# Dilated-attention score masking moved from TensorE to VectorE, with the mix-phase step order, mask constants and SBUF layout adjusted to suit

A Trainium2 kernel in raw Bass, reviewed for correctness before it was run.

## The reference

~~~python
import jax, jax.numpy as jnp
from jax import lax
import numpy as np
D_MODEL = 1024
BATCH = 1
SEQ = 512
DEPTH = 1
HEAD_DIM = 64
SB_HEADS = 8
DIL_GROUPS = ((128, 1), (512, 4), (2048, 16))
DIL_KV_HEADS = 4
DIL_Q_HEADS = DIL_KV_HEADS * len(DIL_GROUPS)
D_FF = 2816
ROPE_THETA = 10000.0
RMS_EPS = 1e-6
Q_BLOCK = 128
SB_W = SB_HEADS * HEAD_DIM
DQ_W = DIL_Q_HEADS * HEAD_DIM
DKV_W = DIL_KV_HEADS * HEAD_DIM
IN_SIZES = (SB_W, SB_W, SB_W, DQ_W, DKV_W, DKV_W, 2 * D_MODEL)
IN_WIDTH = SB_W * 3 + DQ_W + 2 * DKV_W + 2 * D_MODEL
kernel_name = "hybrid_stickbreak_dilated_macaron"
def rmsnorm(x, g):
    xf = x.astype(jnp.float32)
    y = xf * lax.rsqrt(jnp.mean(xf * xf, axis=-1, keepdims=True) + RMS_EPS)
    return (y * g.astype(jnp.float32)).astype(x.dtype)
def swiglu(h, w1, w3, w2):
    return (jax.nn.silu(h @ w1) * (h @ w3)) @ w2
def split_heads(t, n):
    b, s, _ = t.shape
    return t.reshape(b, s, n, HEAD_DIM).transpose(0, 2, 1, 3)
def merge_heads(t):
    b, h, s, dh = t.shape
    return t.transpose(0, 2, 1, 3).reshape(b, s, h * dh)
def rope(t):
    s, dh = t.shape[2], t.shape[3]
    half = dh // 2
    inv_freq = ROPE_THETA ** (-jnp.arange(half, dtype=jnp.float32) / half)
    ang = jnp.arange(s, dtype=jnp.float32)[:, None] * inv_freq[None, :]
    cos, sin = jnp.cos(ang), jnp.sin(ang)
    tf = t.astype(jnp.float32)
    t1, t2 = tf[..., :half], tf[..., half:]
    out = jnp.concatenate([t1 * cos - t2 * sin, t2 * cos + t1 * sin], axis=-1)
    return out.astype(t.dtype)
def stick_breaking_attention(q, k, v):
    s_len = q.shape[2]
    scale = HEAD_DIM ** -0.5
    outs = []
    for i in range(s_len // Q_BLOCK):
        t0, end = i * Q_BLOCK, (i + 1) * Q_BLOCK
        qb, kb, vb = q[:, :, t0:end], k[:, :, :end], v[:, :, :end]
        z = jnp.einsum('bhqd,bhkd->bhqk', qb, kb).astype(jnp.float32) * scale
        t_pos = t0 + jnp.arange(Q_BLOCK)[:, None]
        s_pos = jnp.arange(end)[None, :]
        strict = s_pos < t_pos
        log_not = jnp.where(strict, jax.nn.log_sigmoid(-z), 0.0)
        between = lax.cumsum(log_not, axis=3, reverse=True) - log_not
        a = jnp.where(strict, jnp.exp(jax.nn.log_sigmoid(z) + between), 0.0)
        outs.append(jnp.einsum('bhqk,bhkd->bhqd', a.astype(vb.dtype), vb))
    return jnp.concatenate(outs, axis=2)
def dilated_window_attention(q, k, v):
    b, _, s_len, dh = q.shape
    n_groups = len(DIL_GROUPS)
    nb = s_len // Q_BLOCK
    scale = HEAD_DIM ** -0.5
    qg = q.reshape(b, n_groups, DIL_KV_HEADS, nb, Q_BLOCK, dh).transpose(3, 1, 0, 2, 4, 5)
    def block(args):
        qblk, t0 = args
        t_pos = t0 + jnp.arange(Q_BLOCK)
        outs, lses = [], []
        for g, (window, dil) in enumerate(DIL_GROUPS):
            m = jnp.arange(window // dil + 1)
            idx = t_pos[:, None] - dil * m[None, :]
            valid = idx >= 0
            idx = jnp.maximum(idx, 0)
            kg = jnp.take(k, idx, axis=2)
            vg = jnp.take(v, idx, axis=2)
            sc = jnp.einsum('bhqd,bhqmd->bhqm', qblk[g], kg).astype(jnp.float32) * scale
            sc = jnp.where(valid, sc, -jnp.inf)
            mx = jnp.max(sc, axis=-1, keepdims=True)
            e = jnp.exp(sc - mx)
            den = jnp.sum(e, axis=-1, keepdims=True)
            p = e / den
            outs.append(jnp.einsum('bhqm,bhqmd->bhqd', p.astype(vg.dtype), vg).astype(jnp.float32))
            lses.append(mx + jnp.log(den))
        alpha = jax.nn.softmax(jnp.stack(lses), axis=0)
        return jnp.sum(alpha * jnp.stack(outs), axis=0).astype(v.dtype)
    t0s = jnp.arange(nb, dtype=jnp.int32) * Q_BLOCK
    o = lax.map(block, (qg, t0s))
    return o.transpose(1, 2, 0, 3, 4).reshape(b, DIL_KV_HEADS, s_len, dh)
def setup_inputs(seed: int = 0) -> dict:
    key = jax.random.key(seed)
    ks = jax.random.split(key, 20)
    def w(k, shape, fan_in):
        return jax.random.normal(k, shape, jnp.float32) * fan_in ** -0.5
    def gain(k, shape):
        return 1.0 + 0.05 * jax.random.normal(k, shape, jnp.float32)
    L = DEPTH
    return {
        "x": jax.random.normal(ks[0], (BATCH, SEQ, D_MODEL), jnp.float32),
        "g_ffn1": gain(ks[1], (L, D_MODEL)),
        "w1_a": w(ks[2], (L, D_MODEL, D_FF), D_MODEL),
        "w3_a": w(ks[3], (L, D_MODEL, D_FF), D_MODEL),
        "w2_a": w(ks[4], (L, D_FF, D_MODEL), D_FF),
        "g_mix": gain(ks[5], (L, D_MODEL)),
        "w_in": w(ks[6], (L, D_MODEL, IN_WIDTH), D_MODEL),
        "b_gate": 0.01 * jax.random.normal(ks[7], (L, 2 * D_MODEL), jnp.float32),
        "w_sb_out": w(ks[8], (L, SB_W, D_MODEL), SB_W),
        "w_dil_out": w(ks[9], (L, DKV_W, D_MODEL), DKV_W),
        "w_o": w(ks[10], (L, D_MODEL, D_MODEL), D_MODEL),
        "g_ffn2": gain(ks[11], (L, D_MODEL)),
        "w1_b": w(ks[12], (L, D_MODEL, D_FF), D_MODEL),
        "w3_b": w(ks[13], (L, D_MODEL, D_FF), D_MODEL),
        "w2_b": w(ks[14], (L, D_FF, D_MODEL), D_FF),
        "g_final": gain(ks[15], (D_MODEL,)),
    }
def reference(x, g_ffn1, w1_a, w3_a, w2_a, g_mix, w_in, b_gate, w_sb_out, w_dil_out, w_o,
              g_ffn2, w1_b, w3_b, w2_b, g_final):
    split_points = [int(p) for p in np.cumsum(IN_SIZES)[:-1]]
    for l in range(DEPTH):
        h = rmsnorm(x, g_ffn1[l])
        x = x + 0.5 * swiglu(h, w1_a[l], w3_a[l], w2_a[l])
        h = rmsnorm(x, g_mix[l])
        proj = h @ w_in[l]
        q_sb, k_sb, v_sb, q_dl, k_dl, v_dl, gate_pre = jnp.split(proj, split_points, axis=-1)
        gates = jax.nn.sigmoid(gate_pre + b_gate[l])
        g_sb, g_dl = gates[..., :D_MODEL], gates[..., D_MODEL:]
        y_sb = stick_breaking_attention(split_heads(q_sb, SB_HEADS), split_heads(k_sb, SB_HEADS),
                                        split_heads(v_sb, SB_HEADS))
        y_sb = merge_heads(y_sb) @ w_sb_out[l]
        y_dl = dilated_window_attention(rope(split_heads(q_dl, DIL_Q_HEADS)),
                                        rope(split_heads(k_dl, DIL_KV_HEADS)),
                                        split_heads(v_dl, DIL_KV_HEADS))
        y_dl = merge_heads(y_dl) @ w_dil_out[l]
        x = x + (g_sb * y_sb + g_dl * y_dl) @ w_o[l]
        h = rmsnorm(x, g_ffn2[l])
        x = x + 0.5 * swiglu(h, w1_b[l], w3_b[l], w2_b[l])
    return rmsnorm(x, g_final)
_drawn_inputs = setup_inputs
def setup_inputs(seed=0):
    import zlib
    import numpy as np
    out = dict(_drawn_inputs(seed))
    spreads = {}
    factors = {'b_gate': 31.981, 'g_ffn2': 3.006}
    for name, (base, spread) in spreads.items():
        noise = np.random.default_rng([zlib.crc32(name.encode()), seed]).standard_normal(out[name].shape)
        drawn = base * np.exp(spread * noise) if base else spread * noise
        out[name] = __import__('jax').numpy.asarray(drawn.astype(out[name].dtype))
    for name, factor in factors.items():
        out[name] = (out[name] * factor).astype(out[name].dtype)
    return out
~~~

## The kernel before

This version passed the check below.

Parts that the change does not touch are left out, as marked.

~~~python
from contextlib import ExitStack
import numpy as np
import concourse.bass as bass
from concourse import mybir
P = 128
SEQ = 512
D = 1024
KD = D // P
FF = 2816
NF = FF // P
CHUNKS = ((0, 8), (8, 8), (16, 6))
HD = 64
SB_PAIRS = 4
DL_PAIRS = 2
NG = 3
DIL = 4
BLK = SEQ // P
EPS = 1e-6
NEG = -1e30
RING = 4
Q = 3
QW = Q * P
HALF = SEQ // 2
PLAIN = (5, 4)
MIX_ORDER = ([("k", 0, 0), ("q", 0, 0), ("v", 0, 0), ("k", 1, 0), ("q", 1, 0), ("v", 1, 0),
              ("rk", 0, 0), ("k", 2, 0), ("q", 2, 0), ("v", 2, 0), ("rq", 0, 0), ("rq", 0, 1),
              ("k", 3, 0), ("q", 3, 0), ("v", 3, 0), ("rq", 0, 2), ("rv", 0, 0)]
             + [("rk", 1, 0)] + [("rq", 1, g) for g in range(NG)] + [("rv", 1, 0)])
FFN_A = 0
MIX = 2 * NF + len(CHUNKS) * KD
MIX_UNITS = len(MIX_ORDER)
GATE = MIX + MIX_UNITS
END = GATE + 2 * KD
WO = END + 2 * KD
FFN_B = WO + KD
UNITS = FFN_B + 2 * NF + len(CHUNKS) * KD
SB_FILL = ((3, 1), (1, 1), (3, 2), (2, 2), (3, 2), (2, 2), (1, 2), (1, 1))
DL_FILL = (2,) * 16
START_STEPS = ([(kind, k) for k in range(KD // 2) for kind in ("x", "slice")]
               + [("w", 0), ("sq", 0), ("sq", 1)] + [("x", k) for k in range(KD // 2, KD)]
               + [("sq", 2), ("w", 1), ("sq", 3), ("sq", 4), ("w", 2), ("sq", 5), ("sq", 6), ("w", 3), ("sq", 7)])
WARM = 9
OUT_POOL = (0, 1)
GATE_COLS = ((0, 1024), (1024, 512))
END_COLS = ((0, 1024), (1024, 256))
SB_BANKS = (((1, 0), (3, 384)), ((2, 0),), ((0, 0),))
SB_WIDTH = (512, 256, 512)
SB_AT = (0, 512, 768)
def chunk_base(base, c):
    return base + sum(2 * n + KD for _, n in CHUNKS[:c])
def unit_width(u):
    for base in (FFN_A, FFN_B):
# ... lines 53 to 66 left out
def mix_schedule():
    s = []
    halves = [(half, u) for u in range(MIX, END)
              for half in (("Us",) if u >= GATE and (u - GATE) % 2 else ("Ua", "Ub"))]
    def fill(n):
        for _ in range(n):
            half, u = halves.pop(0)
            s.append((half, u))
            if MIX < u <= GATE and half == ("Ub" if MIX_ORDER[u - 1 - MIX][0] in ("rq", "rk") else "Ua"):
                s.append(("fin", u - 1))
            if half == "Ub" and u >= GATE:
                s.append(("gate", u))
            if half == "Us":
                s.append(("merge", u))
    fill(2)
    s.append(("norm", 1))
    fill(5)
    s.append(("scores", 0))
    for h in range(2 * SB_PAIRS):
        fill(SB_FILL[h][0])
        if h:
            s.append(("y", h - 1))
        s.append(("suffix", h))
        if h:
            s.append(("ysplit", h - 1))
        fill(SB_FILL[h][1])
        s.append(("scores", h + 1) if h + 1 < 2 * SB_PAIRS else ("dscores", (0, 0)))
        s.append(("pv", h))
    blocks = [(j, r) for j in range(2 * DL_PAIRS) for r in range(DIL)]
    for n, (j, r) in enumerate(blocks):
        s.append(("dadd", (j, r)))
        fill(DL_FILL[n] - 1)
        if n == 0:
            s.append(("y", 2 * SB_PAIRS - 1))
        if n == 1:
            s.append(("ysplit", 2 * SB_PAIRS - 1))
        if n + 1 < len(blocks):
            s.append(("dscores", blocks[n + 1]))
        fill(1)
        if r == 0 and j:
            s.append(("dpv", j - 1))
        s.append(("dturn", (j, r)))
        s.append(("dlo", (j, r)))
        if r == 0 and j:
            s.append(("dy", j - 1))
        if r == 1 and j:
            s.append(("dysplit", j - 1))
    fill(len(halves))
    s.append(("dpv", 2 * DL_PAIRS - 1))
    s.append(("dy", 2 * DL_PAIRS - 1))
    s.append(("dysplit", 2 * DL_PAIRS - 1))
    return s
MIX_STEPS = mix_schedule()
FINS = [w for kind, w in MIX_STEPS if kind == "fin"]
# ... lines 121 to 126 left out
KEYS = [u for u in FINS if mix_kind(u)[0] in ("k", "rk")]
ROPES = [u for u in FINS if mix_kind(u)[0] in ("rq", "rk")]
TURNED = [u for u in FINS if mix_kind(u)[0] in ("v", "rv")]
def build(nc, A, out):
    F32, F32R, BF16 = mybir.dt.float32, mybir.dt.float32r, mybir.dt.bfloat16
    ALU, ACT, AX = mybir.AluOpType, mybir.ActivationFunctionType, mybir.AxisListType
    ctx = ExitStack()
    with ctx:
        def sb(name, shape, dt=F32, where=ctx):
            return where.enter_context(nc.sbuf_tensor(name, shape, dt))
        def sem(name):
            return ctx.enter_context(nc.semaphore(name))
# ... lines 139 to 141 left out
        w_raw = sb("w_raw", [P, RING, KD * P])
        w_hi = sb("w_hi", [P, RING, KD * P], F32R)
        w_lo = sb("w_lo", [P, RING, KD * P], F32R)
        rstd = sb("rstd", [P, SEQ])
        gains = sb("gains", [P, 4, KD])
        bias = sb("bias", [P, 2, KD])
        hbias = sb("hbias", [P, 2, KD])
        ones = sb("ones", [P, P])
        cos = sb("cos", [P, SEQ])
        sin = sb("sin", [P, SEQ])
        identf = sb("identf", [P, P])
        tri = sb("tri", [P, P], F32R)
        negones = sb("negones", [P, P], F32R)
        identb = sb("identb", [P, P], BF16)
        mask_sb = sb("mask_sb", [P, P], BF16)
        mask_g0 = sb("mask_g0", [P, DIL, SEQ], BF16)
        mask_g12 = sb("mask_g12", [P, 2 * P], BF16)
        rope2 = sb("rope2", [P, 2, SEQ])
        roped = sb("roped", [P, SEQ])
        ysum = sb("ysum", [P, SEQ])
        stats = sb("stats", [P, 2, 4])
        col = sb("col", [P, BLK])
        mean = roped
        scale_col = col[:]
        with ExitStack() as ffn:
            ssum = sb("ssum", [P, SEQ], F32, ffn)
            sq = sb("sq", [P, 2, SEQ], F32, ffn)
            hid_hi = sb("hid_hi", [P, 8, SEQ], F32R, ffn)
            hid_lo = sb("hid_lo", [P, 8, SEQ], F32R, ffn)
            gate = sb("gate", [P, 2, SEQ], F32, ffn)
            up = sb("up", [P, 2, SEQ], F32, ffn)
            prod = sb("prod", [P, 2, SEQ], F32, ffn)
# ... lines 174 to 183 left out
        with ExitStack() as mix:
# ... lines 185 to 188 left out
            with ExitStack() as att:
# ... lines 190 to 196 left out
                    sk2 = sb("sk2", [P, 2, 2, SEQ], F32R, s)
                    sk_lo = sb("sk_lo", [P, 2, 2, SEQ], F32R, s)
                pT_hi = sb("pT_hi", [P, DIL, SEQ], F32R, att)
                pT_lo = sb("pT_lo", [P, DIL, SEQ], F32R, att)
                prob = sb("prob", [P, 2, 6 * P], F32, att)
                dq2, dk2, dk_lo, dv = ([None, None] for _ in range(4))
                def dl_buffers(jp, where):
                    dq2[jp] = sb(f"dq2_{jp}", [P, 2, NG, SEQ], F32R, where)
                    dk2[jp] = sb(f"dk2_{jp}", [P, 2, SEQ], F32R, where)
                    dk_lo[jp] = sb(f"dk_lo{jp}", [P, 2, SEQ], F32R, where)
                    dv[jp] = sb(f"dv{jp}", [P, DIL, 2 * P], F32R, where)
                dl_buffers(1, att)
                with ExitStack() as s:
                    unused_start = sb("unused_start", [P, 256], F32, s)
                    dl_buffers(0, s)
                unused = sb("unused", [P, 3976], F32, att)
                gsb_tiles = sb("gsb_tiles", [P, KD, SEQ], F32, att)
            with ExitStack() as end:
                mg_hi = sb("mg_hi", [P, KD, SEQ], F32R, end)
                mg_lo = sb("mg_lo", [P, KD, SEQ], F32R, end)
                gdl = sb("gdl", [P, 2, SEQ], F32, end)
                part = sb("part", [P, 2, SEQ], F32, end)
        acc_pair = [ctx.enter_context(nc.psum_tensor(f"acc_pair{i}", [P, 2 * SEQ], F32)) for i in range(RING // 2)]
        acc = [acc_pair[i // 2][:, i % 2 * SEQ:(i % 2 + 1) * SEQ] for i in range(RING)]
        pair_bank = ctx.enter_context(nc.psum_tensor("pair_bank", [P, 2 * SEQ], F32))
        bank = [pair_bank[:, 0:SEQ], pair_bank[:, SEQ:2 * SEQ]]
        bank += [ctx.enter_context(nc.psum_tensor(f"bank{i}", [P, SEQ], F32))[:] for i in (2, 3)]
        x_loaded = [sem(f"x_loaded{k}") for k in range(KD)]
        const_loaded = sem("const_loaded")
        w_loaded = [sem(f"w_loaded{i}") for i in range(RING)]
        slice_loaded = [sem(f"slice_loaded{i}") for i in range(KD // 2)]
# ... lines 228 to 289 left out
        ys_done = sem("ys_done")
        ds_done = sem("ds_done")
        max_step = sem("max_step")
        p_done = sem("p_done")
        p_step = sem("p_step")
        p_scaled = sem("p_scaled")
        pt_turned = sem("pt_turned")
        pt_hi_done = sem("pt_hi_done")
        pt_split = sem("pt_split")
        gate_done = sem("gate_done")
        merge_step = sem("merge_step")
        mg_hi_done = sem("mg_hi_done")
        mg_lo_done = sem("mg_lo_done")
        y_ready = sem("y_ready")
        out_stored = sem("out_stored")
        N_CONST = 9
        def gsb(m):
            return gsb_tiles[:, KD - 1 - m, :]
        def wait_lo(engine, u0, i):
            engine.wait_ge(wlo_done, 4 * i + (u0 + 1))
        def head_rows(h):
            return slice(HD * (h % 2), HD * (h % 2) + HD)
        def stacked(w, head):
            what, pair, g = mix_kind(w)
            if what == "q":
                return sq2[:, pair % 2, head, :]
            if what == "k":
                return sk2[:, pair % 2, head, :]
            return dq2[pair][:, head, g, :] if what == "rq" else dk2[pair][:, head, :]
        def v_parts(t):
            v = t.rearrange("p b (x c) -> p b x c", c=HD)
# ... lines 321 to 340 left out
        def _(sp):
# ... lines 342 to 351 left out
                    for j in range(RING if first and c == 0 else 0, 2 * n):
                        load(u + j, 0, w13[2 * f0 + j])
                    u += 2 * n
                    for m in range(KD):
                        load(u + m, 0, w2[m, :, f0 * P:(f0 + n) * P])
            for kind, n in START_STEPS:
                if kind == "x":
                    sp.dma_start(x[:, n, :], A["xT"][:, n, :]).then_inc(x_loaded[n], 16)
                    if n == 0:
                        sp.dma_start(gains[:], A["gains"]).then_inc(gains_loaded, 16)
                elif kind == "slice":
                    sp.dma_start(w_raw[:, :, slice_cols(n)], A["wfirst"][n]).then_inc(slice_loaded[n], 16)
                elif kind == "w":
                    sp.dma_start(w_raw[:, n, late_half], A["w13a"][n, :, late_half]).then_inc(w_loaded[n], 16)
            for t, name in ((bias, "bias"), (cos, "cos"), (sin, "sin"), (identf, "identf"),
                            (trif, "trif"), (identb, "identb"), (mask_sb, "mask_sb"), (mask_g0, "mask_g0"),
                            (mask_g12, "mask_g12")):
                dst = t if name == "trif" else t[:]
                if name[0:4] == "mask" or name == "identb":
                    dst = dst.bitcast(mybir.dt.uint16)
                sp.dma_start(dst, A[name]).then_inc(const_loaded, 16)
            ffn(FFN_A, A["w13a"], A["w2a"], True)
            for u in range(MIX, END):
                if u < GATE:
                    load(u, 0, A["wmix"][u - MIX])
                else:
                    c, n = GATE_COLS[(u - GATE) % 2]
                    load(u, 0, A["wgate"][(u - GATE) // 2, :, c:c + n])
                if u - 7 in KEYS:
                    sp.wait_ge(op_hi_done, split_parts(u - 7 - MIX + 1))
                    for head in (0, 1):
                        key = stacked(u - 7, head).bitcast(F32)
# ... lines 384 to 400 left out
        def _(act):
# ... lines 402 to 531 left out
            for kind, w in MIX_STEPS:
# ... lines 533 to 553 left out
                elif kind == "fin":
# ... lines 555 to 568 left out
                    if what == "v" and pair >= 2:
                        act.wait_ge(pv_done, 2 * pair - 2)
                    if n == through(("rv", 0, 0)):
                        act.wait_ge(pv_done, 2 * SB_PAIRS)
                    if what in ("v", "rv"):
                        act.activation(dst, src, ACT.Copy).then_inc(op_hi_done, 1)
# ... lines 575 to 578 left out
                elif kind == "scores":
                    for b in range(3):
# ... lines 581 to 583 left out
                        if w:
                            act.wait_ge(a_split, 3 * (w - 1) + b + 1)
                        act.activation(e, bank[b][:, 0:SB_WIDTH[b]], ACT.Abs).then_inc(soft_step, 1)
                        act.wait_ge(soft_step, 3 * t + 1)
                        act.activation(e, e, ACT.Exp, scale=-1.0).then_inc(soft_step, 1)
                        act.wait_ge(soft_step, 3 * t + 2)
                        act.activation(e, e, ACT.Ln, bias=1.0).then_inc(soft_step, 1)
                elif kind == "suffix":
                    if w == 2 * SB_PAIRS - 1:
                        act.preload_act_table_set("exp_and_others")
                    for b in range(3):
                        act.wait_ge(suffix_done, 3 * w + b + 1)
                        act.activation(ebuf[:, SB_AT[b]:SB_AT[b] + SB_WIDTH[b]], bank[b][:, 0:SB_WIDTH[b]],
                                       ACT.Exp).then_inc(a_done, 1)
                    for b in range(3):
                        cols = slice(SB_AT[b], SB_AT[b] + SB_WIDTH[b])
                        act.wait_ge(a_done, 3 * w + b + 1)
                        act.activation(spA_hi[:, cols], ebuf[:, cols], ACT.Copy).then_inc(a_hi_done, 1)
                elif kind in ("y", "dy"):
                    rows, other = head_rows(w), head_rows(w + 1)
                    n = w + (2 * SB_PAIRS if kind == "dy" else 0)
                    act.wait_ge(pv_done, n + 1)
                    if n >= 2:
                        act.wait_ge(ys_done, n - 1)
                    act.activation(ysum[rows, :], bank[3][other, :], ACT.Copy).then_inc(y_cross_done, 1)
                elif kind in ("ysplit", "dysplit"):
                    rows = head_rows(w)
                    if kind == "ysplit":
                        act.wait_ge(y_whole, w + 1)
                        act.activation(ys_hi[rows, w // 2, :], ysum[rows, :], ACT.Copy).then_inc(ys_hi_done, 1)
                    else:
                        act.wait_ge(y_whole, 2 * SB_PAIRS + w + 1)
                        act.activation(yd_hi[rows, w // 2, :].rearrange("c (p r) -> c r p", r=DIL),
                                       ysum[rows, :].rearrange("c (r p) -> c r p", r=DIL),
                                       ACT.Copy).then_inc(ys_hi_done, 1)
                elif kind == "dscores":
                    n = DIL * w[0] + w[1]
                    act.wait_ge(max_step, 2 * (n + 1))
                    if n >= 2:
                        act.wait_ge(pt_turned, n - 1)
                    if n == 0:
                        act.wait_ge(pv_done, 2 * SB_PAIRS)
                    act.activation(prob[:, n % 2, :], pair_bank[:, 0:6 * P], ACT.Exp,
                                   bias=stats[:, n % 2, 1:2], scale=HD ** -0.5,
                                   accum_out=stats[:, n % 2, 2:3]).then_inc(p_done, 1)
                elif kind == "dadd":
                    n = DIL * w[0] + w[1]
                    act.wait_ge(p_step, 3 * n + 3)
                    act.activation(prob[:, n % 2, 0:SEQ], prob[:, n % 2, 0:SEQ], ACT.Copy,
                                   scale=stats[:, n % 2, 3:4]).then_inc(p_scaled, 1)
                elif kind == "dturn":
                    j, r = w
                    n = DIL * j + r
                    act.wait_ge(pt_turned, n + 1)
                    if r == 0 and j:
                        act.wait_ge(pv_done, 2 * SB_PAIRS + j)
                    act.activation(pT_hi[:, :, r * P:(r + 1) * P], bank[2].rearrange("p (b c) -> p b c", b=DIL),
                                   ACT.Copy).then_inc(pt_hi_done, 1)
# ... lines 642 to 664 left out
            act.wait_ge(spread_done, 2)
            act.activation(rstd[:], bank[1], ACT.Copy).then_inc(spread_kept, 1)
        @block.gpsimd
        def _(pool):
# ... lines 669 to 671 left out
            for jp in range(DL_PAIRS):
                if jp:
                    pool.wait_ge(pv_done, 2 * SB_PAIRS)
                for head in (0, 1):
                    pool.memset(dk_lo[jp][head_rows(head + 1), head, :].bitcast(F32), 0.0).then_inc(zeros_done, 1)
            for n, m in enumerate(OUT_POOL):
                pool.wait_ge(spread_kept, 1)
# ... lines 679 to 681 left out
        def _(dve):
# ... lines 683 to 688 left out
            def prep(m, n):
                g = gains[:, n, m:m + 1]
                if n:
                    dve.tensor_scalar(xg_hi[:, m, :], x[:, m, :], g, None, ALU.mult).then_inc(xg_hi_done, 1)
                dve.wait_ge(xg_hi_done, KD * n + m + 1)
                dve.scalar_tensor_tensor(xg_lo[:, m, :], x[:, m, :], g, xg_hi[:, m, :].bitcast(F32),
                                         ALU.mult, ALU.subtract).then_inc(xg_lo_done, 1)
            def add_square(m, n):
                if m:
                    dve.wait_ge(sq_done, KD * n + m + 1)
                    if m > 1:
                        dve.wait_ge(sum_done, (KD - 1) * n + m - 1)
                    dve.tensor_tensor(ssum[:], ssum[:], sq[:, m % 2, :], ALU.add).then_inc(sum_done, 1)
            def norm(n):
                dve.wait_ge(sumsq_done, n + 1)
                dve.tensor_scalar(mean[:], bank[0], 1.0 / D, EPS, ALU.mult, ALU.add).then_inc(mean_done, 1)
                dve.wait_ge(rms_done, n + 1)
                dve.reciprocal(rstd[:], mean[:]).then_inc(rstd_done, 1)
# ... lines 707 to 898 left out
            for kind, w in MIX_STEPS:
# ... lines 900 to 908 left out
                elif kind == "gate":
                    dve.wait_ge(unit_done, w + 1)
                    if w == GATE + 6:
                        dve.wait_ge(pv_done, 2 * SB_PAIRS + 2)
                    dve.tensor_tensor(gsb((w - GATE) // 2), acc[w % RING][:], rstd[:],
                                      ALU.mult).then_inc(acc_read[w % RING], 1)
# ... lines 915 to 923 left out
                elif kind == "fin":
# ... lines 925 to 935 left out
                    elif what in ("rq", "rk"):
# ... lines 937 to 943 left out
                        dve.wait_ge(rope_step, 2 * t + 1)
                        dve.tensor_tensor(roped[:], src, turn, ALU.add).then_inc(rope_step, 1)
                        dve.wait_ge(rope_step, 2 * t + 2)
                        dve.wait_ge(op_hi_done, split_parts(fin))
# ... lines 948 to 958 left out
                elif kind == "scores":
                    for b in range(3):
# ... lines 961 to 963 left out
                        dve.scalar_tensor_tensor(ebuf[:, cols], bank[b][:, 0:SB_WIDTH[b]], 0.0, ebuf[:, cols],
                                                 ALU.max, ALU.add).then_inc(sp_step, 1)
                        dve.wait_ge(sp_step, 2 * t + 1)
                        if w:
                            dve.wait_ge(pv_done, w)
                        dve.tensor_copy(spA_hi[:, cols], ebuf[:, cols]).then_inc(sp_step, 1)
                        dve.wait_ge(sp_step, 2 * t + 2)
# ... lines 971 to 980 left out
                elif kind in ("y", "dy"):
                    rows = head_rows(w)
                    n = w + (2 * SB_PAIRS if kind == "dy" else 0)
                    dve.wait_ge(y_cross_done, n + 1)
                    dve.tensor_tensor(ysum[rows, :], ysum[rows, :], bank[3][rows, :], ALU.add).then_inc(y_whole, 1)
                elif kind == "ysplit":
                    rows = head_rows(w)
                    dve.wait_ge(y_whole, w + 1)
                    dve.wait_ge(ys_hi_done, w + 1)
                    dve.tensor_tensor(ys_lo[rows, w // 2, :], ysum[rows, :], ys_hi[rows, w // 2, :].bitcast(F32),
                                      ALU.subtract).then_inc(ys_done, 1)
                elif kind == "dysplit":
                    rows = head_rows(w)
                    natural = lambda t: t[rows, w // 2, :].rearrange("c (p r) -> c r p", r=DIL)
                    dve.wait_ge(y_whole, 2 * SB_PAIRS + w + 1)
                    dve.wait_ge(ys_hi_done, 2 * SB_PAIRS + w + 1)
                    dve.tensor_tensor(natural(yd_lo), ysum[rows, :].rearrange("c (r p) -> c r p", r=DIL),
                                      natural(yd_hi).bitcast(F32), ALU.subtract).then_inc(ys_done, 1)
                elif kind == "dscores":
                    j, r = w
                    n = DIL * j + r
                    t = stats[:, n % 2, :]
                    dve.wait_ge(ds_done, n + 1)
                    dve.tensor_reduce(t[:, 0:1], pair_bank[:, 0:6 * P], AX.X, ALU.max).then_inc(max_step, 1)
                    dve.wait_ge(max_step, 2 * n + 1)
                    dve.tensor_scalar(t[:, 1:2], t[:, 0:1], -HD ** -0.5, None, ALU.mult).then_inc(max_step, 1)
                elif kind == "dadd":
                    j, r = w
                    n = DIL * j + r
                    t = stats[:, n % 2, :]
                    p = prob[:, n % 2, :]
                    own = p[:, r * P:(r + 1) * P]
                    dve.wait_ge(p_done, n + 1)
                    dve.reciprocal(t[:, 3:4], t[:, 2:3]).then_inc(p_step, 1)
                    for g in (1, 2):
                        if g == 2:
                            dve.wait_ge(p_step, 3 * n + 2)
                        dve.tensor_tensor(own, own, p[:, SEQ + (g - 1) * P:SEQ + g * P],
                                          ALU.add).then_inc(p_step, 1)
                elif kind == "dlo":
                    j, r = w
                    n = DIL * j + r
                    if r == 0 and j:
                        dve.wait_ge(pv_done, 2 * SB_PAIRS + j)
                    dve.wait_ge(pt_hi_done, n + 1)
                    dve.tensor_tensor(pT_lo[:, :, r * P:(r + 1) * P], bank[2].rearrange("p (b c) -> p b c", b=DIL),
                                      pT_hi[:, :, r * P:(r + 1) * P].bitcast(F32), ALU.subtract).then_inc(pt_split, 1)
            for i in range(KD // 4):
                for j in range(8):
# ... lines 1030 to 1036 left out
                    else:
# ... lines 1038 to 1041 left out
                        if m:
                            dve.wait_ge(mg_lo_done, m)
                        dve.tensor_tensor(part[:, 0, :], gsb(m), part[:, 1, :], ALU.add).then_inc(merge_step, 1)
                        dve.wait_ge(merge_step, m + 1)
                        dve.wait_ge(mg_hi_done, m + 1)
# ... lines 1047 to 1055 left out
            dve.wait_ge(sumsq_done, 4)
            dve.tensor_scalar(col[:], bank[2][:, 0:BLK], 1.0 / D, EPS, ALU.mult, ALU.add).then_inc(mean_done, 1)
            dve.wait_ge(rms_done, 4)
            dve.reciprocal(col[:], col[:]).then_inc(rstd_done, 1)
# ... lines 1060 to 1064 left out
        def _(pe):
            def product(o, w_h, w_l, r_h, r_l, first, last, check=False):
                pe.matmul(o, w_h, r_h, start=first, stop=False, skip_group_check=check)
                pe.matmul(o, w_h, r_l, start=False, stop=False, skip_group_check=check)
# ... lines 1069 to 1075 left out
            def bank_free(u0, i):
# ... lines 1077 to 1087 left out
                else:
                    pe.wait_ge(op_lo_done, split_parts(last - MIX + 1))
            def unit(u0, i, rhs, ks, before=None, half=None):
                s = u0 % RING
                n = len(ks)
# ... lines 1093 to 1102 left out
                if half != 0:
                    mm.then_inc(unit_done, 1)
            xg = lambda k: (xg_hi[:, k, :], xg_lo[:, k, :])
            hid = lambda k: (hid_hi[:, k, :], hid_lo[:, k, :])
            K8 = list(range(KD))
            def norm(n):
                pe.wait_ge(sum_done, (KD - 1) * (n + 1))
                pe.matmul(bank[0], ones[:], ssum[:], start=True, stop=True).then_inc(sumsq_done, 1)
            def quarter_products(o, w_h, w_l, r_h, r_l, first=False):
                for q in range(Q):
# ... lines 1113 to 1155 left out
            def ffn(base, fb, n_norm):
                for c, (f0, n) in enumerate(CHUNKS):
# ... lines 1158 to 1185 left out
                    for half in (0, 1):
                        for m in (0, 1):
                            unit(u + m, 0, hid, ks,
                                 (lambda k: pe.wait_ge(hid_lo_done, fb + f0 + k + 1)) if m == 0 else None, half=half)
                    for m in range(2, KD):
                        if m == KD - 1 and c < len(CHUNKS) - 1:
# ... lines 1192 to 1199 left out
            for kind, w in MIX_STEPS:
                if kind == "Us":
                    pe.wait_ge(ys_done, 2 * SB_PAIRS)
                    unit(w, 0, ys, K8[0:SB_PAIRS])
                elif kind == "Ua":
                    unit(w, 0, xg, K8, (lambda k: pe.wait_ge(xg_lo_done, KD + k + 1)) if w == MIX else None, half=0)
                elif kind == "Ub":
                    unit(w, 0, xg, K8, (lambda k: pe.wait_ge(xg_lo_done, KD + k + 1)) if w == MIX else None, half=1)
                elif kind == "norm":
                    norm(w)
                elif kind == "fin":
# ... lines 1211 to 1214 left out
                    for b in range(BLK):
                        mm = pe.transpose(acc[w % RING][:, b * P:(b + 1) * P], raw[:, w % 2, b * P:(b + 1) * P],
                                          identf[:])
                    mm.then_inc(turned, 1)
                elif kind == "scores":
                    hp, a = w // 2, w % 2
# ... lines 1221 to 1224 left out
                    if w == 0:
                        pe.wait_ge(mean_done, 2)
                        pe.wait_ge(consts_made, 3)
                        pe.wait_ge(const_loaded, 16 * N_CONST)
                    for b, parts in enumerate(SB_BANKS):
                        if w:
# ... lines 1231 to 1238 left out
                        for i, col in parts:
                            mm = pe.matmul(bank[b][:, col:col + P], identb[:], mask_sb[:], start=False, stop=False,
                                           skip_group_check=True)
                        mm.then_inc(z_done, 1)
                elif kind == "suffix":
                    for b, parts in enumerate(SB_BANKS):
                        need = (2, 2, 3)[b]
                        pe.wait_ge(sp_split, 3 * w + need)
                        for i, col in parts:
                            for j in range(i, BLK):
# ... lines 1249 to 1253 left out
                                mm = pe.matmul(o, m[:], spA_lo[:, at], start=False, stop=True, skip_group_check=True)
                        mm.then_inc(suffix_done, 1)
                elif kind == "pv":
                    hp = w // 2
# ... lines 1258 to 1261 left out
                    for i in range(BLK):
                        b, col = sb_block(i)
                        at = slice(SB_AT[b] + col, SB_AT[b] + col + SEQ - P * i)
                        mm = pv_product(w, sv[:, hp % 2, i, :], spA_hi[:, at], spA_lo[:, at], P * i, i == 0,
                                        i == BLK - 1)
                    mm.then_inc(pv_done, 1)
                elif kind == "dscores":
                    j, r = w
                    jp, n = j // 2, DIL * j + r
                    rows = slice(HD * (j % 2), HD * (j % 2) + HD)
                    own = slice(r * P, (r + 1) * P)
                    pe.wait_ge(op_lo_done, split_parts(through(("rq", jp, NG - 1), ("rk", jp, 0))))
                    pe.wait_ge(twin_done, 32 * (KEYS.index(MIX + MIX_ORDER.index(("rk", jp, 0))) + 1))
                    pe.wait_ge(zeros_done, 2 * (jp + 2))
                    a = j % 2
                    if n:
                        pe.wait_ge(p_done, n)
                    else:
                        pe.wait_ge(a_done, 6 * SB_PAIRS)
                    for g in range(NG):
                        o = bank[1][:, (g - 1) * P:g * P] if g else bank[0]
                        keys = own if g else slice(0, SEQ)
                        pe.matmul(o, dq2[jp][:, a, g, own], dk2[jp][:, a, keys], start=g < 2, stop=False,
                                  skip_group_check=True)
                        pe.matmul(o, dq2[jp][:, a, g, own], dk_lo[jp][:, a, keys], start=False, stop=False,
                                  skip_group_check=True)
                    pe.matmul(bank[0], identb[:], mask_g0[:, r, :], start=False, stop=True, skip_group_check=True)
                    pe.matmul(bank[1][:, 0:2 * P], identb[:], mask_g12[:], start=False, stop=True,
                              skip_group_check=True).then_inc(ds_done, 1)
                elif kind == "dturn":
                    j, r = w
                    n = DIL * j + r
                    pe.wait_ge(p_scaled, n + 1)
                    if n:
                        pe.wait_ge(pt_split, n)
                    for b in range(DIL):
                        mm = pe.transpose(bank[2][:, b * P:(b + 1) * P], prob[:, n % 2, b * P:(b + 1) * P], identf[:])
                    mm.then_inc(pt_turned, 1)
                elif kind == "dpv":
                    jp = w // 2
                    pe.wait_ge(op_lo_done, split_parts(through(("rv", jp, 0))))
                    pe.wait_ge(pt_split, DIL * (w + 1))
                    pe.wait_ge(y_whole, 2 * SB_PAIRS + w)
                    for b in range(DIL):
                        mm = pv_product(w, dv[jp][:, b, :], pT_hi[:, b, :], pT_lo[:, b, :], 0, b == 0, b == DIL - 1)
                    mm.then_inc(pv_done, 1)
            with pe.Fori(0, KD // 4) as i:
                for j in range(0, 8, 2):
                    unit(END + j, 2 * i, xg, K8)
                    if j == 0:
                        pe.wait_ge(ys_done, 2 * (SB_PAIRS + DL_PAIRS))
                    unit(END + j + 1, 2 * i, yd, K8[0:DL_PAIRS])
            for m in range(KD):
                unit(WO + m, 0, lambda k: (mg_hi[:, k, :], mg_lo[:, k, :]), K8,
                     (lambda k: pe.wait_ge(mg_lo_done, k + 1)) if m == 0 else None)
            ffn(FFN_B, NF, 2)
            for part_sum, sm, count in ((ssum[:], sum_done, 3 * (KD - 1) + KD - 2), (sq[:, (KD - 1) % 2, :], sq_done, 4 * KD)):
                pe.wait_ge(sm, count)
                for b in range(BLK):
                    last = sm is sq_done and b == BLK - 1
                    mm = pe.matmul(bank[2][:, b:b + 1], part_sum[:, b * P:(b + 1) * P], ones[:, 0:1],
                                   start=sm is sum_done and b == 0, stop=last, skip_group_check=True)
            mm.then_inc(sumsq_done, 1)
            pe.wait_ge(rstd_done, 4)
            for spread in bank[0:2]:
                for b in range(BLK):
                    mm = pe.matmul(spread[:, b * P:(b + 1) * P], scale_col[:, b:b + 1].to_broadcast([P, P]), identf[:],
                                   start=b == 0, stop=b == BLK - 1, skip_group_check=True)
                mm.then_inc(spread_done, 1)
def constants():
    half = HD // 2
# ... lines 1333 to 1337 left out
    i = np.arange(P)
    t = DIL * i[:, None, None, None] + np.arange(DIL)[None, :, None, None]
    s = DIL * i[None, None, None, :] + np.arange(DIL)[None, None, :, None]
    ok0 = (t - s >= 0) & (t - s <= P)
    back = i[:, None] - i[None, :]
    ok12 = np.concatenate([back >= 0, (back >= 0) & (back % 4 == 0)], 1)
    def bf16_bits(v):
        return (np.asarray(v, np.float32).view(np.uint32) >> 16).astype(np.uint16)
    return {
        "cos": np.cos(ang.astype(np.float64)).astype(np.float32)[row],
        "sin": np.sin(ang.astype(np.float64)).astype(np.float32)[row] * sign.astype(np.float32),
        "identf": np.eye(P, dtype=np.float32),
        "trif": -(i[:, None] >= i[None, :]).astype(np.float32),
        "identb": bf16_bits(np.eye(P)),
        "mask_sb": bf16_bits(np.where(i[:, None] < i[None, :], 0.0, NEG)),
        "mask_g0": bf16_bits(np.where(ok0, 0.0, NEG)).reshape(P, DIL, SEQ),
        "mask_g12": bf16_bits(np.where(ok12, 0.0, NEG)),
    }
def kernel(**inputs):
    import concourse.bacc as bacc
    from concourse.bass_utils import run_bass_kernel_spmd
    a = {k: np.asarray(v) for k, v in inputs.items()}
    def units(w):
        k, m = w.shape
        return w.reshape(k // P, P, m // P, P).transpose(2, 1, 0, 3).reshape(m // P, P, k)
    def pairs(w1, w3):
        return np.stack([units(w1), units(w3)], 1).reshape(2 * NF, P, D)
    win = units(a["w_in"][0])
    SBT, DQT = SB_PAIRS, NG * DL_PAIRS
    first = {"q": 0, "k": SBT, "v": 2 * SBT, "rq": 3 * SBT, "rk": 3 * SBT + DQT, "rv": 3 * SBT + DQT + DL_PAIRS}
    order = [first[what] + DL_PAIRS * g + pair for what, pair, g in MIX_ORDER]
    gate0 = first["rv"] + DL_PAIRS
# ... lines 1370 to 1385 left out
    A = {n: nc.dram_tensor("in_" + n, v.shape, mybir.dt.from_np(v.dtype), kind="ExternalInput").ap()
         for n, v in arrays.items()}
    out = nc.dram_tensor("out", (P, KD, SEQ), mybir.dt.float32, kind="ExternalOutput").ap()
# ... lines 1389 to 1393 left out
~~~

## The change

The dilated branch no longer adds its masks with identity matmuls. One VectorE `tensor_tensor_reduce` adds `mask_dl` while it moves the scores from `pair_bank` to `prob` and takes the row maximum, and ScalarE then exponentiates `prob` in place. The score banks are therefore free after that single read, so TensorE can start the next block earlier. The two dilated masks become one `[P, DIL, 6 * P]` constant, `unused` shrinks by the same number of bytes, and the fill pattern and the place of `dadd` are re-timed.

~~~diff
--- before.py
+++ after.py
@@ -33,9 +33,9 @@
 END = GATE + 2 * KD
 WO = END + 2 * KD
 FFN_B = WO + KD
 UNITS = FFN_B + 2 * NF + len(CHUNKS) * KD
-SB_FILL = ((3, 1), (1, 1), (3, 2), (2, 2), (3, 2), (2, 2), (1, 2), (1, 1))
+SB_FILL = ((3, 1), (1, 1), (4, 1), (2, 2), (4, 1), (3, 1), (2, 2), (1, 1))
 DL_FILL = (2,) * 16
 START_STEPS = ([(kind, k) for k in range(KD // 2) for kind in ("x", "slice")]
                + [("w", 0), ("sq", 0), ("sq", 1)] + [("x", k) for k in range(KD // 2, KD)]
                + [("sq", 2), ("w", 1), ("sq", 3), ("sq", 4), ("w", 2), ("sq", 5), ("sq", 6), ("w", 3), ("sq", 7)])
@@ -79,9 +79,9 @@
             if half == "Us":
                 s.append(("merge", u))
     fill(2)
     s.append(("norm", 1))
-    fill(5)
+    fill(4)
     s.append(("scores", 0))
     for h in range(2 * SB_PAIRS):
         fill(SB_FILL[h][0])
         if h:
@@ -93,14 +93,14 @@
         s.append(("scores", h + 1) if h + 1 < 2 * SB_PAIRS else ("dscores", (0, 0)))
         s.append(("pv", h))
     blocks = [(j, r) for j in range(2 * DL_PAIRS) for r in range(DIL)]
     for n, (j, r) in enumerate(blocks):
-        s.append(("dadd", (j, r)))
         fill(DL_FILL[n] - 1)
         if n == 0:
             s.append(("y", 2 * SB_PAIRS - 1))
         if n == 1:
             s.append(("ysplit", 2 * SB_PAIRS - 1))
+        s.append(("dadd", (j, r)))
         if n + 1 < len(blocks):
             s.append(("dscores", blocks[n + 1]))
         fill(1)
         if r == 0 and j:
@@ -153,10 +153,9 @@
         tri = sb("tri", [P, P], F32R)
         negones = sb("negones", [P, P], F32R)
         identb = sb("identb", [P, P], BF16)
         mask_sb = sb("mask_sb", [P, P], BF16)
-        mask_g0 = sb("mask_g0", [P, DIL, SEQ], BF16)
-        mask_g12 = sb("mask_g12", [P, 2 * P], BF16)
+        mask_dl = sb("mask_dl", [P, DIL, 6 * P], BF16)
         rope2 = sb("rope2", [P, 2, SEQ])
         roped = sb("roped", [P, SEQ])
         ysum = sb("ysum", [P, SEQ])
         stats = sb("stats", [P, 2, 4])
@@ -208,9 +207,9 @@
                 dl_buffers(1, att)
                 with ExitStack() as s:
                     unused_start = sb("unused_start", [P, 256], F32, s)
                     dl_buffers(0, s)
-                unused = sb("unused", [P, 3976], F32, att)
+                unused = sb("unused", [P, 3592], F32, att)
                 gsb_tiles = sb("gsb_tiles", [P, KD, SEQ], F32, att)
             with ExitStack() as end:
                 mg_hi = sb("mg_hi", [P, KD, SEQ], F32R, end)
                 mg_lo = sb("mg_lo", [P, KD, SEQ], F32R, end)
@@ -301,9 +300,9 @@
         mg_hi_done = sem("mg_hi_done")
         mg_lo_done = sem("mg_lo_done")
         y_ready = sem("y_ready")
         out_stored = sem("out_stored")
-        N_CONST = 9
+        N_CONST = 8
         def gsb(m):
             return gsb_tiles[:, KD - 1 - m, :]
         def wait_lo(engine, u0, i):
             engine.wait_ge(wlo_done, 4 * i + (u0 + 1))
@@ -363,10 +362,9 @@
                     sp.dma_start(w_raw[:, :, slice_cols(n)], A["wfirst"][n]).then_inc(slice_loaded[n], 16)
                 elif kind == "w":
                     sp.dma_start(w_raw[:, n, late_half], A["w13a"][n, :, late_half]).then_inc(w_loaded[n], 16)
             for t, name in ((bias, "bias"), (cos, "cos"), (sin, "sin"), (identf, "identf"),
-                            (trif, "trif"), (identb, "identb"), (mask_sb, "mask_sb"), (mask_g0, "mask_g0"),
-                            (mask_g12, "mask_g12")):
+                            (trif, "trif"), (identb, "identb"), (mask_sb, "mask_sb"), (mask_dl, "mask_dl")):
                 dst = t if name == "trif" else t[:]
                 if name[0:4] == "mask" or name == "identb":
                     dst = dst.bitcast(mybir.dt.uint16)
                 sp.dma_start(dst, A[name]).then_inc(const_loaded, 16)
@@ -618,13 +616,9 @@
                                        ACT.Copy).then_inc(ys_hi_done, 1)
                 elif kind == "dscores":
                     n = DIL * w[0] + w[1]
                     act.wait_ge(max_step, 2 * (n + 1))
-                    if n >= 2:
-                        act.wait_ge(pt_turned, n - 1)
-                    if n == 0:
-                        act.wait_ge(pv_done, 2 * SB_PAIRS)
-                    act.activation(prob[:, n % 2, :], pair_bank[:, 0:6 * P], ACT.Exp,
+                    act.activation(prob[:, n % 2, :], prob[:, n % 2, :], ACT.Exp,
                                    bias=stats[:, n % 2, 1:2], scale=HD ** -0.5,
                                    accum_out=stats[:, n % 2, 2:3]).then_inc(p_done, 1)
                 elif kind == "dadd":
                     n = DIL * w[0] + w[1]
@@ -1000,9 +994,14 @@
                     j, r = w
                     n = DIL * j + r
                     t = stats[:, n % 2, :]
                     dve.wait_ge(ds_done, n + 1)
-                    dve.tensor_reduce(t[:, 0:1], pair_bank[:, 0:6 * P], AX.X, ALU.max).then_inc(max_step, 1)
+                    if n >= 2:
+                        dve.wait_ge(pt_turned, n - 1)
+                    if n == 0:
+                        dve.wait_ge(pv_done, 2 * SB_PAIRS)
+                    dve.tensor_tensor_reduce(prob[:, n % 2, :], pair_bank[:, 0:6 * P], mask_dl[:, r, :], 1.0, NEG, ALU.add, ALU.max,
+                                             accum_out=t[:, 0:1]).then_inc(max_step, 1)
                     dve.wait_ge(max_step, 2 * n + 1)
                     dve.tensor_scalar(t[:, 1:2], t[:, 0:1], -HD ** -0.5, None, ALU.mult).then_inc(max_step, 1)
                 elif kind == "dadd":
                     j, r = w
@@ -1274,21 +1273,19 @@
                     pe.wait_ge(twin_done, 32 * (KEYS.index(MIX + MIX_ORDER.index(("rk", jp, 0))) + 1))
                     pe.wait_ge(zeros_done, 2 * (jp + 2))
                     a = j % 2
                     if n:
-                        pe.wait_ge(p_done, n)
+                        pe.wait_ge(max_step, 2 * n - 1)
                     else:
                         pe.wait_ge(a_done, 6 * SB_PAIRS)
                     for g in range(NG):
                         o = bank[1][:, (g - 1) * P:g * P] if g else bank[0]
                         keys = own if g else slice(0, SEQ)
                         pe.matmul(o, dq2[jp][:, a, g, own], dk2[jp][:, a, keys], start=g < 2, stop=False,
                                   skip_group_check=True)
-                        pe.matmul(o, dq2[jp][:, a, g, own], dk_lo[jp][:, a, keys], start=False, stop=False,
-                                  skip_group_check=True)
-                    pe.matmul(bank[0], identb[:], mask_g0[:, r, :], start=False, stop=True, skip_group_check=True)
-                    pe.matmul(bank[1][:, 0:2 * P], identb[:], mask_g12[:], start=False, stop=True,
-                              skip_group_check=True).then_inc(ds_done, 1)
+                        mm = pe.matmul(o, dq2[jp][:, a, g, own], dk_lo[jp][:, a, keys], start=False, stop=g != 1,
+                                       skip_group_check=True)
+                    mm.then_inc(ds_done, 1)
                 elif kind == "dturn":
                     j, r = w
                     n = DIL * j + r
                     pe.wait_ge(p_scaled, n + 1)
@@ -1349,10 +1346,10 @@
         "identf": np.eye(P, dtype=np.float32),
         "trif": -(i[:, None] >= i[None, :]).astype(np.float32),
         "identb": bf16_bits(np.eye(P)),
         "mask_sb": bf16_bits(np.where(i[:, None] < i[None, :], 0.0, NEG)),
-        "mask_g0": bf16_bits(np.where(ok0, 0.0, NEG)).reshape(P, DIL, SEQ),
-        "mask_g12": bf16_bits(np.where(ok12, 0.0, NEG)),
+        "mask_dl": bf16_bits(np.where(np.concatenate([ok0.reshape(P, DIL, SEQ),
+                                                      np.repeat(ok12[:, None, :], DIL, 1)], 2), 0.0, NEG)),
     }
 def kernel(**inputs):
     import concourse.bacc as bacc
     from concourse.bass_utils import run_bass_kernel_spmd
~~~

## The check

The check is the build for the chip, then a run in the instruction-level simulator with its race detector on. The run must end, and the outputs must be finite and agree with the reference within bounds. The ways it can end:

A. it passes
B. a data race: two accesses to the same memory (SBUF, PSUM or DRAM) that nothing orders, a PSUM bank conflict among them
C. a semaphore race: a wait that different increments can meet, or an increment or clear that is not ordered with a wait and can change what the wait sees
D. deadlock or hang: instructions wait on each other for ever, whether the build finds the cycle, the simulator stops, or the run times out
E. NaN or inf turns up in an output or on the way
F. wrong values: finite, but they differ from the reference by more than the check allows
G. a read of memory that was never written or still holds another tile's data, or an access out of bounds
H. the build refuses the kernel: no space, an operand or instruction that the hardware rules do not allow, or a check of the builder such as low-precision accumulation
I. the chip stops the program with an error

## The review, before the run

**Least trusted: the SBUF overlay of `gsb_tiles` on `dl_buffers(0, s)`.** The masks grow from 4096 + 512 to 6144 bytes per partition, which is +1536. `unused` loses 384 floats, which is -1536. `gsb_tiles` therefore keeps its absolute address, while the attention buffers below it move up 1536 bytes. The relative layout has changed.

Offsets are counted from where the inner stack opens and where `unused` later begins:
- `unused_start` is 0–1024 and `dq2_0` ends at 13312.
- `dk2_0` ends at 17408 and `dk_lo0` at 21504.
- `dv0` is 21504–25600.
- `gsb(m)` is tile `KD - 1 - m`, 2048 bytes each. It began at 15904 and now begins at 3592·4 = 14368.
- `gsb(2)` is tile 5. It was 26144–28192, clear of `dv0`. It is now 24608–26656 and covers the last 992 bytes of `dv0`, that is block `b = 3`, columns 8–255.

The only guard is `if w == GATE + 6: dve.wait_ge(pv_done, 2 * SB_PAIRS + 2)`. That is m = 3, the first tile that overlapped in the old layout. Now m = 2 (`GATE + 4`) overlaps as well and has no such wait.

Positions in the schedule:
- 36 halves precede the blocks (2 + 4 + 30), and each block takes two.
- The gate halves start at 44, so `GATE + 4` takes halves 50 and 51, in block 7.
- `Us` of `GATE + 5` is half 52, in block 8, and its `merge` follows at once.
- `dpv(1)`, the last reader of `dv0`, comes after half 53, later in block 8.

The gate write in block 7 reaches `dpv(1)` through `pt_split` 8. It is ordered, but it replaces live V data.

The merge body is not shown. Since the end phase adds `gsb(m)` to `part`, the merge must leave g_sb·y_sb in `gsb(2)`, so VectorE rewrites it there. After `Us` of `GATE + 5`, besides waits for `op_lo_done`, `twin_done` and `zeros_done` that `dscores` of block 8 and `dpv(0)` had already met, TensorE reaches `dpv(1)` through these waits:
- `max_step` 17, from block 8's scores, which VectorE handled in block 7;
- `pt_split` 8, from block 7;
- `y_whole` 9, from block 4;
- the weight split and accumulator release for `GATE + 6`, presumably done ahead by the ring of four.

None of these follows the merge, and the merge waits for no `pv_done` 10. So a VectorE write and a TensorE read of the same bytes are unordered. Without a race report, head 1 would still come out wrong.

**Later tiles.** m = 3..7 are behind the guard. `dk2_0` and `dk_lo0` are last read by block 7's scores, before `dpv(1)`. m = 0 and 1 start at 26656 or above and are clear.

**`pair_bank`.** In the dilated blocks ScalarE no longer reads it. TensorE's `max_step >= 2n - 1` means block n-1's reduce is done. Safe.

**`prob`.** The VectorE write waits for `pt_turned` n-1, and for `pv_done` 8 at n = 0. ScalarE waits for `max_step` 2(n+1), after both VectorE steps. Safe. PV of head 7 needs nothing from VectorE after that wait, so no cycle.

**`stats`.** `dadd(n-1)` precedes `dscores(n)` on both engines, and in it VectorE waits for `p_done` and ScalarE for `p_step`, so slots are not reused early.

**Accumulation flags.** g = 2 with `start=False` finds bits that g = 1's start cleared over the bank, as the Trainium skill's PSUM page describes. The missing stop on g = 1 matches the stick-breaking scores, which are also read without one.

**Constants.** Eight DMAs against `N_CONST = 8`. VectorE sees `mask_dl` loaded through `ds_done`, since TensorE waited for `const_loaded`. The mask shape (P, 4, 768) matches the bank columns.

**Schedule.** The fills total 36 before and after. `scores` 0/2/4/6 still follow their k and q fins (halves 2/4, 8/10, 16/18, 26/28). Key-copy DMAs need only a weight lead of one unit.

**Numerics.** Every row keeps its diagonal, and the mask is finite.

**Build.** Total SBUF is unchanged. One PSUM input and one SBUF input is allowed.

A 4%, B 67%, C 1%, D 4%, E 1%, F 17%, G 3%, H 3%, I 0%

Forecast: B.

## The result

The version failed with a data race.

~~~text
RaceCondition: Single-core race (core 0)
READ(dv0) without proper synchronization with prior op WRITE(gsb_tiles) which is DVE instruction #617, but this READ is only synchronized with DVE instructions through #615.
Prior Instruction I-4154 : DVE TensorScalarPtr wait:S[gate_done]>=3 out=[dt.float32@gsb_tiles_set+2560:[[4096, 128], [1, 512]]] in=[dt.float32@gsb_tiles_set+2560:[[4096, 128], [1, 512]], 1, dt.float32@acc_pair1_set+512:[[1024, 128], [1, 512]]] op0=AluOpType.add reverse0=False op1=AluOpType.mult reverse1=False apply_transpose=False is_tensor_scalar_addr=False is_scalar_tensor_tensor=True is_tensor_tensor_scan=False negate_second_output=False  update:S[acc_read3]++1
Current Instruction I-8960 :  PE Matmult out=[dt.float32@bank3_set:[[512, 128], [1, 512]]] in=[dt.float32r@pT_hi_set+1536:[[2048, 128], [1, 512]], dt.float32r@dv0_set+896:[[1024, 128], [1, 128]]] start_tensor_calc=False stop_tensor_calc=False tile_size=(128, 128) tile_position=(0, 0) 
~~~

## The repair

A later version passed the same check. Against the failing version:

~~~diff
--- before.py
+++ after.py
@@ -194,25 +194,24 @@
                     sv = sb("sv", [P, 2, BLK, 2 * P], F32R, s)
                     sq2 = sb("sq2", [P, 2, 2, SEQ], F32R, s)
                     sk2 = sb("sk2", [P, 2, 2, SEQ], F32R, s)
                     sk_lo = sb("sk_lo", [P, 2, 2, SEQ], F32R, s)
                 pT_hi = sb("pT_hi", [P, DIL, SEQ], F32R, att)
                 pT_lo = sb("pT_lo", [P, DIL, SEQ], F32R, att)
                 prob = sb("prob", [P, 2, 6 * P], F32, att)
                 dq2, dk2, dk_lo, dv = ([None, None] for _ in range(4))
                 def dl_buffers(jp, where):
+                    dv[jp] = sb(f"dv{jp}", [P, DIL, 2 * P], F32R, where)
                     dq2[jp] = sb(f"dq2_{jp}", [P, 2, NG, SEQ], F32R, where)
                     dk2[jp] = sb(f"dk2_{jp}", [P, 2, SEQ], F32R, where)
                     dk_lo[jp] = sb(f"dk_lo{jp}", [P, 2, SEQ], F32R, where)
-                    dv[jp] = sb(f"dv{jp}", [P, DIL, 2 * P], F32R, where)
                 dl_buffers(1, att)
                 with ExitStack() as s:
-                    unused_start = sb("unused_start", [P, 256], F32, s)
                     dl_buffers(0, s)
                 unused = sb("unused", [P, 3592], F32, att)
                 gsb_tiles = sb("gsb_tiles", [P, KD, SEQ], F32, att)
             with ExitStack() as end:
                 mg_hi = sb("mg_hi", [P, KD, SEQ], F32R, end)
                 mg_lo = sb("mg_lo", [P, KD, SEQ], F32R, end)
                 gdl = sb("gdl", [P, 2, SEQ], F32, end)
                 part = sb("part", [P, 2, SEQ], F32, end)
         acc_pair = [ctx.enter_context(nc.psum_tensor(f"acc_pair{i}", [P, 2 * SEQ], F32)) for i in range(RING // 2)]
@@ -558,18 +557,20 @@
                     elif what in ("rq", "rk"):
                         act.wait_ge(rope_step, 2 * (ROPES.index(w) + 1))
                         src = roped[:]
                     else:
                         act.wait_ge(turned, TURNED.index(w) + 1)
                         dst = v_parts(sv[:, pair % 2, :, :] if what == "v" else dv[pair][:])[0]
                         src = acc[w % RING][:].rearrange("p (b a c) -> p b a c", b=BLK, a=2)
                     if what == "k" and pair >= 2:
                         act.wait_ge(z_done, 3 * (2 * pair - 2))
+                    if what == "rv" and pair == 0:
+                        act.wait_ge(z_done, 6 * SB_PAIRS)
                     if what == "v" and pair >= 2:
                         act.wait_ge(pv_done, 2 * pair - 2)
                     if n == through(("rv", 0, 0)):
                         act.wait_ge(pv_done, 2 * SB_PAIRS)
                     if what in ("v", "rv"):
                         act.activation(dst, src, ACT.Copy).then_inc(op_hi_done, 1)
                     else:
                         for head in (0, 1):
                             rows = head_rows(head)
~~~

## Which parts matter

Each of these was run through the same check:

- only the part of the repair at lines 203 to 203 (from `dq2[jp] = sb(f"dq2_{jp}", [P, 2, NG, SEQ], F32R, where)`) of the failing version: was refused by the build ("ValueError: Tensor name 'dv1' already used (TensorDebugInfo(tensor_name='dv1', format='NHC', shape=VecI64([128, 4, 256]))) /   line 1387, in kernel: build(nc, A, out) /   line 208, in build: dl_buffers(1, att)")
- only the part of the repair at lines 567 to 567 (from `if what == "v" and pair >= 2:`) of the failing version: failed with a data race, as before
- the repair without its part at lines 206 to 209 (from `dv[jp] = sb(f"dv{jp}", [P, DIL, 2 * P], F32R, where)`) of the failing version: was refused by the build ("ValueError: Tensor name 'dv1' already used (TensorDebugInfo(tensor_name='dv1', format='NHC', shape=VecI64([128, 4, 256]))) /   line 1389, in kernel: build(nc, A, out) /   line 208, in build: dl_buffers(1, att)")
- the repair without its part at lines 567 to 567 (from `if what == "v" and pair >= 2:`) of the failing version: passed the check

## Why

**The fault** is an address overlap made by `unused = sb("unused", [P, 3592], F32, att)` together with the unchanged order inside `dl_buffers(0, s)`. The larger mask constant lies below every attention buffer and moves them all up 1536 bytes per partition. `unused` shrinks by 384 floats, also 1536 bytes, so `gsb_tiles` keeps its place and slides down relative to `dv0`.

Byte offsets from the start of the inner stack:
- `unused_start` ends at 1024, `dq2_0` at 13312, `dk2_0` at 17408, `dk_lo0` at 21504, and `dv0` at 25600.
- `gsb_tiles` began at 3976·4 = 15904 and now begins at 3592·4 = 14368.
- `gsb(2)` is tile 5. It was 26144–28192, clear of `dv0`. It is now 24608–26656 and covers columns 8–255 of block 3 of `dv0`.

The guard `if w == GATE + 6:` with `dve.wait_ge(pv_done, 2 * SB_PAIRS + 2)` protects from m = 3 on. That was the first overlapping tile in the old layout, and m = 2 now comes before it.

**The message** fits. `gsb_tiles_set+2560` is 5·512, so tile 5 and m = 2. The write waits for `gate_done` 3 and reads `acc_pair1_set+512`, which is `acc[3]`. GATE is 90, so GATE + 5 = 95 and 95 % 4 = 3: this is the merge of GATE + 5. The read at `dv0_set+896` is block 3, columns 128–255.

Counting the fills, 36 halves precede the dilated blocks and each block takes two. `Us` of GATE + 5 is half 52 in block 8 (from 0), and its merge follows. Half 53 and then `dpv(1)` come later in that block. `dpv(1)` waits for `pt_split` 8, which `dlo` of block 7 gives before the merge in VectorE order. No printed wait makes TensorE wait for the merge, or the merge for `dpv(1)`. Which instruction #615 is, the print does not say.

The race is only part of the harm. The earlier gate write into `gsb(2)`, at half 51 in block 7, is ordered before `dpv(1)` but already replaces V values it needs.

**The repair** puts `dv` first in `dl_buffers` and drops `unused_start`. `dv0` is then 0–4096, below all of `gsb_tiles`. `dk_lo0` ends at 24576, 32 bytes below `gsb(2)`. The first tile over any of these buffers is again m = 3, behind the guard. This removes the overlap, so it is a cure.

The runs agree. Without the added ScalarE wait the repair passes, and with that wait alone the race remains. The two layout parts were not separated: keeping both `dv` lines names `dv1` twice and the build refuses, and removing the old lines alone was not run. Moving `dv1` as well is a side effect of the shared function.

The `z_done` wait looks redundant. The fin of `("rv", 0, 0)` comes at half 34, after `scores` 7 in TensorE order, and ScalarE already waits for `turned` from that fin.

**Not settled:** whether less would do. By arithmetic, dropping `unused_start` alone ends `dv0` at 24576, clear of `gsb(2)` (not run). What `unused_start` kept apart is not shown.

Moving the guard to GATE + 4 would not work (not run). In code order the gate step of GATE + 4 comes first, then `dlo` of block 7, then `dpv(1)` in block 8. VectorE would wait at the gate for `pv_done` 10, while `dpv(1)` waits for `pt_split` 8 from the `dlo` behind it.

## On a chip

Yes, it would do harm: by the code's offsets and step order, the gate write alone, which is ordered ahead of `dpv(1)`, puts gate values over block 3 of `dv0`, so head 1 of the dilated attention would come out wrong at any timing. The merge could also write while TensorE reads. This rests on the code; it was not run on a chip.

## The review in hindsight

The review was right in letter and place. The deciding step was computing each buffer's offset instead of accepting the equal +1536 and −1536: "`gsb(2)` is tile 5. It was 26144–28192, clear of `dv0`. It is now 24608–26656". It then compared the first overlapping tile with the tile the guard names.

It also separated the gate write, which is ordered through `pt_split` 8 but destroys live data, from the merge write, which nothing orders. The tool named the merge of m = 2 against a read of block 3, as the review worked out without seeing the merge body. It inferred that body from the later use of `gsb(m)` in `part`, and marked the accumulator release as presumed. No real flaw shows in the step that decided it.

## What to carry to other kernels

When a filler allocation is resized to keep a total or an address fixed, recompute the offset of every buffer that shares the space, because a balanced sum can still slide one overlay across another. Then check each hand-placed guard wait against the first piece that now overlaps, since a guard tied to one tile index may not hold in another layout. If a piece now overlaps before the guard, look at the schedule before moving the wait: the buffer's last reader may itself need later work from the waiting engine, so that moving the wait would deadlock and the layout or the step order has to change instead.
